# Hyena and RG-LRU mixing block, product-key expert layer, final norm

A Trainium2 kernel in Tile, and a series of changes to it. Each change is traced through the code, then its result is given.

`front` normalises the input, runs a chain of weight projections on TensorE and interleaves with them, as Python generators, the filter network, the Hyena convolution and the `rglru` recurrence. Each fp32 operand of the large products is split into two fp16 halves, and `mm3` adds three of their products in PSUM. `proj` writes one `pp` tile and then evacuates the previous one, while weights stream through `wf` and `wh` buffers ahead of use. `peer` selects experts, runs 128 expert rows through both tables, accumulates in eight `ob` banks, and applies the last norm before the stores. Slots of tagged pools and the tracked reads and writes of tiles order the engines.

## The inputs

The reference program's inputs, by name, type and shape:

~~~text
x: float32 [1, 512, 1024]
meta: float32 [16, 1024]
g_final: float32 [1024]
g_mix: float32 [1, 1024]
w_in: float32 [1, 1024, 5632]
b_gate: float32 [1, 2048]
hy_conv_w: float32 [1, 3, 1536]
hy_conv_b: float32 [1, 1536]
hy_w1: float32 [1, 33, 64]
hy_b1: float32 [1, 64]
hy_w2: float32 [1, 64, 64]
hy_b2: float32 [1, 64]
hy_w3: float32 [1, 64, 1024]
hy_b3: float32 [1, 1024]
hy_freq: float32 [1, 2, 64]
hy_skip: float32 [1, 512]
hy_out: float32 [1, 512, 1024]
rg_conv_w: float32 [1, 2, 4, 1024]
rg_conv_b: float32 [1, 2, 1024]
rg_gate_w: float32 [1, 2, 2, 8, 128, 128]
rg_gate_b: float32 [1, 2, 2, 1024]
rg_lambda: float32 [1, 2, 1024]
rg_out: float32 [1, 1024, 1024]
w_out: float32 [1, 1024, 1024]
g_ffn: float32 [1, 1024]
peer_wq: float32 [1, 1024, 2048]
peer_keys: float32 [1, 8, 2, 128, 128]
peer_u: float32 [1, 16384, 1024]
peer_v: float32 [1, 16384, 1024]
~~~

## The kernel

This version passes the check below. Parts that the changes do not touch are left out, as marked.

~~~python
import math
from contextlib import ExitStack
import numpy as np
import concourse.bass as bass
import concourse.tile as tile
from concourse import mybir
F32 = mybir.dt.float32
F16 = mybir.dt.float16
U32 = mybir.dt.uint32
AF = mybir.ActivationFunctionType
OP = mybir.AluOpType
AX = mybir.AxisListType
PSUM = bass.MemoryType.PSUM
DRAM = bass.MemoryType.DRAM
D = 1024
SEQ = 512
META = 16
L = SEQ + META
HL = L // 2
EPS = 1e-6
D_HY = 512
FFN = 64
NK = 128
TOPK = 16
MAGIC = 12582912.0
FN = 5
FC = 106
NF = FN * FC
EC = 88
NCAND = 50
TG = 64
TD = SEQ - TG
CH = 16
NCH = TD // CH
S_N = 64.0
S_W = 2048.0
S_K = 1024.0
S_C = 64.0
S_E = 16.0
S_Y = 4.0
S_YH = 16.0
S_HO = 1024.0
S_XC = 32.0
S_RGW = 512.0
S_YR = 16.0
S_M = 32.0
S_KEY = 512.0
S_G = 4096.0
S_P = 64.0
S_V = 128.0
VEC = {}
# ... lines 52 to 56 left out
NVEC = _o
class Kernel:
    def __init__(self, ctx, tc, a, out, dbg=None):
        self.ctx, self.tc, self.nc, self.a, self.out = ctx, tc, tc.nc, a, out
        self.dbg = dbg
        self.keep = ctx.enter_context(tc.tile_pool(name="keep", bufs=1))
        self.wp = ctx.enter_context(tc.tile_pool(name="wp", bufs=1))
        self.jobs = []
        self.loaded = {}
        self.ready = {}
        self.nl = 0
        self.evac = None
        self.nr = 0
    def dump(self, name, ap):
        if self.dbg is not None and name in self.dbg:
            self.nc.sync.dma_start(self.dbg[name], ap)
    def split(self, hi, lo, src, s):
        self.nc.scalar.activation(hi, src, AF.Copy, scale=s)
        self.nc.vector.scalar_tensor_tensor(lo, src, s, hi, op0=OP.mult, op1=OP.subtract)
    def mm3(self, ps, lh, ll, rh, rl, first, last):
        mm = self.nc.tensor.matmul
        mm(ps, lh, rh, start=first, stop=False)
        mm(ps, lh, rl, start=False, stop=False)
        mm(ps, ll, rh, start=False, stop=last)
    WF = 3
    RGP = 0.95
    WH = 4
    def w_load(self, upto):
        while self.nl <= min(upto, len(self.jobs) - 1):
            src, s, n, dst = self.jobs[self.nl]
            t = self.wp.tile([128, D], F32, name="wf", bufs=self.WF)
            self.nc.sync.dma_start(t[:, :n], src)
            self.loaded[self.nl] = t
            self.nl += 1
    def w_prep(self, upto):
        while self.nr <= min(upto, len(self.jobs) - 1):
            i = self.nr
            self.w_load(i)
            src, s, n, dst = self.jobs[i]
            t = self.loaded.pop(i)
            if dst is None:
                h = self.wp.tile([128, 2, D], F16, name="wh", bufs=self.WH)
                hi, lo = h[:, 0, :n], h[:, 1, :n]
                self.ready[i] = h
            else:
                hi, lo = dst()
                self.ready[i] = None
            self.split(hi, lo, t[:, :n], s)
            self.nr += 1
            self.w_load(i + self.WF)
    def w_get(self, i):
        self.w_prep(i + self.WH - 2)
        return self.ready.pop(i)
    def rsqrt_mean(self, pool, ps, n, y):
        nc = self.nc
        halves = 2 if n > 512 else 1
        ms = pool.tile([128, n], F32, name="ms")
        t = pool.tile([128, n], F32, name="rt")
        msv = ms.rearrange("p (h w) -> p h w", h=halves)
        nc.vector.tensor_scalar(msv, ps[:, :halves, :n // halves], 1.0 / D, EPS, op0=OP.mult, op1=OP.add)
        nc.scalar.activation(y, ms, AF.Abs_reciprocal_sqrt)
        nc.vector.scalar_tensor_tensor(t, ms, -0.5, y, op0=OP.mult, op1=OP.mult)
        nc.vector.tensor_tensor(t, t, y, OP.mult)
        nc.vector.scalar_tensor_tensor(y, t, 1.5, y, op0=OP.add, op1=OP.mult)
    def norm_apply(self, pool, tag, x, g, rs, dst, n):
        nc = self.nc
        prev = None
        for c in range(9):
            if c < 8:
                nt = pool.tile([128, n], F32, name="nt_" + g, tag=tag, bufs=2)
                nc.vector.scalar_tensor_tensor(nt, x(c), self.vec(g, c), rs, op0=OP.mult, op1=OP.mult)
                nc.scalar.activation(dst[:, 0, c, :], nt, AF.Copy, scale=S_N)
            if prev is not None:
                nc.vector.scalar_tensor_tensor(dst[:, 1, c - 1, :], prev, S_N, dst[:, 0, c - 1, :],
                                               op0=OP.mult, op1=OP.subtract)
            prev = nt
    def vec(self, name, i=0, n=1):
        o, c = VEC[name]
        return self.vt[:, o + i:o + i + n]
    def sin_args(self, pool, ps, bias, freq):
        nc = self.nc
        arg = pool.tile([FFN, L], F32, name="arg", tag="arg", bufs=2)
        kk = pool.tile([FFN, L], F32, name="kk", tag="arg", bufs=2)
# ... lines 140 to 150 left out
    def filter_mlp(self, p, psum, layer, hs, h1, h2):
        nc = self.nc
        o = L
        lhs, rhs, dst = ((hs[:33, o:o + FFN], hs[:33, :L], h1), (hs[:FFN, o + FFN:o + 2 * FFN], h1, h2[:FFN, :]))[layer]
        b = o + 2 * FFN + layer
        ps = psum.tile([128, 2, 512], F32, name="ps_f", tag="pg")
        for h in range(2):
            nc.tensor.matmul(ps[:FFN, h, :HL], lhs, rhs[:, h * HL:(h + 1) * HL], start=True, stop=True)
        yield
        arg = self.sin_args(p, ps[:FFN, :, :HL], hs[:FFN, b:b + 1], hs[:FFN, b + 2:b + 3])
        yield
        nc.scalar.activation(dst, arg, AF.Sin)
    def filter_taps(self, p, psum, w3, h2, pq, dec):
        nc, a = self.nc, self.a
        wf = p.tile([FFN + 1, D_HY], F32, name="w3f")
# ... lines 166 to 168 left out
        def mms(j):
            n = min(FC, L - j * FC)
            ps = psum.tile([128, 2, 512], F32, name="ps_k", tag="pg")
            for h in range(2):
                nc.tensor.matmul(ps[:n, h, :], h2[:, j * FC:j * FC + n], w3[:, h * D_HY:(h + 1) * D_HY],
                                 start=True, stop=True)
            return ps
        def taps(j, ps):
            n = min(FC, L - j * FC)
            for s in range(2):
                kp = p.tile([FC, D_HY], F32, name="kp", bufs=4)
# ... lines 180 to 198 left out
    def filter_dft(self, p, psum, hy, pq, kri):
        nc, a = self.nc, self.a
        kcs = []
        def load(f):
            if f < FN:
                kc = p.tile([FC, 2, 2, FN, FC], F16, name="kc", bufs=3)
                nc.sync.dma_start(kc, a["kdft"][f])
                kcs.append(kc)
# ... lines 207 to 209 left out
        for f in range(FN):
            load(f + 2)
            kc = kcs[f]
            ps = psum.tile([128, 2, 512], F32, name="ps_kf", tag="pg")
# ... lines 214 to 218 left out
            kr = hy.tile([FC, 2, D_HY], F32, name="kri", tag="kr", bufs=FN + 1)
# ... lines 220 to 222 left out
    def flush_evac(self):
        if self.evac is not None:
            f, self.evac = self.evac, None
            f()
    def proj(self, psum, full, evac, bg=()):
        nc = self.nc
        w = self.w_get(self.wi)
        self.wi += 1
        ps = psum.tile([128, 2, 512], F32, name="ps_p", tag="pp")
        n = self.n
        for c in range(8):
            lh, ll = w[:, 0, c * 128:(c + 1) * 128], w[:, 1, c * 128:(c + 1) * 128]
            if full:
                for x, y in ((lh, 0), (lh, 1), (ll, 0)):
                    for h in range(2):
                        nc.tensor.matmul(ps[:, h, :HL], x, n[:, y, c, h * HL:(h + 1) * HL],
                                         start=(c == 0 and x is lh and y == 0), stop=(c == 7 and x is ll))
            else:
                self.mm3(ps[:, 0, :], lh, ll, n[:, 0, c, META:], n[:, 1, c, META:], c == 0, c == 7)
        self.flush_evac()
        self.evac = lambda: evac(ps)
        for g in bg:
            next(g, None)
    def front(self, xt, acc):
        nc, tc, a, keep = self.nc, self.tc, self.a, self.keep
        ctx = ExitStack()
        psum = ctx.enter_context(tc.tile_pool(name="psf", bufs=2, space=PSUM))
        fr = ctx.enter_context(tc.tile_pool(name="fr", bufs=1))
        jobs = self.jobs
        w_in = a["w_in"]
        def add(src, s, n=D, dst=None):
            jobs.append((src, s, n, dst))
# ... lines 255 to 269 left out
            def d(i=i):
                v = p3["rgw"].rearrange("p s u j -> p s (u j)")
                return v[:, 0, i * D:(i + 1) * D], v[:, 1, i * D:(i + 1) * D]
# ... lines 273 to 295 left out
        self.vt = keep.tile([128, NVEC], F32, name="vt")
        self.ones = keep.tile([128, 128], F32, name="ones")
        nc.gpsimd.memset(self.ones, 1.0)
        n = fr.tile([128, 2, 8, L], F16, name="n", tag="n")
        self.n = n
        y_hy = fr.tile([128, 2, 4, SEQ], F16, name="y_hy")
        p2 = ctx.enter_context(ExitStack())
        hy = p2.enter_context(tc.tile_pool(name="hy", bufs=1))
        kri = []
        pf = ctx.enter_context(ExitStack())
        fp = pf.enter_context(tc.tile_pool(name="filt", bufs=1, side="right"))
        hs = fp.tile([FFN + 1, L + 2 * FFN + 4], F32, name="hs")
# ... lines 308 to 312 left out
        self.ident = keep.tile([128, 128], F32, name="ident")
        nc.sync.dma_start(self.ident, a["ident"])
        for name, shape, dt in (("iota", [128, 128], F16), ("iof", [128, NCAND], F32), ("sel", [128, 2, 128], F32),
                                ("fold", [128, TG], F32)):
            t = keep.tile(shape, dt, name=name)
            nc.gpsimd.dma_start(t, a[name])
            setattr(self, name, t)
        h1 = fp.tile([FFN, L], F32, name="h1")
        h2 = fp.tile([FFN + 1, L], F32, name="h2")
        pq = fp.tile([FC, 2, 2, FN, D_HY], F16, name="pq")
        dec = fp.tile([FC, FN, D_HY], F32, name="dec")
        w3 = fp.tile([FFN + 1, 2 * D_HY], F32, name="w3")
        nc.sync.dma_start(w3, a["hy_small"][:, L + 2 * FFN + 4:])
        nc.sync.dma_start(dec, a["dec"])
        nc.gpsimd.memset(h2[FFN:FFN + 1, :], 1.0)
        mlp = [self.filter_mlp(fp, psum, i, hs, h1, h2) for i in range(2)]
        next(mlp[0])
        next(mlp[0])
        with tc.tile_pool(name="nrm", bufs=1, side="right") as np_:
            pn = psum.tile([128, 2, 512], F32, name="ps_n", tag="pp")
            sq = None
            for c in range(8):
                t = np_.tile([128, L], F32, name="sq", bufs=4)
                nc.scalar.activation(t, xt[:, c, :], AF.Square)
                if c in (4, 6):
                    sq = t
                    continue
                if c > 4:
                    nc.vector.tensor_tensor(sq, sq, t, OP.add)
                    t = sq
                for h in range(2):
                    nc.tensor.matmul(pn[:, h, :HL], self.ones, t[:, h * HL:(h + 1) * HL], start=c == 0, stop=c == 7)
            self.w_prep(0)
            rs = np_.tile([128, L], F32, name="rs")
            self.rsqrt_mean(np_, pn, L, rs)
            next(mlp[0], None)
            next(mlp[1])
            self.norm_apply(np_, "nt", lambda c: xt[:, c, :], 'g_mix', rs, n, L)
            self.w_prep(1)
        self.dump("n", n)
        self.wi = 0
        u = hy.tile([128, 4, L], F32, name="u")
        def conv3(ps, blk, dst, lo):
            pad = hy.tile([128, L + 2], F32, name="pad", bufs=2)
            nc.gpsimd.memset(pad[:, 0:1], 0.0)
            nc.gpsimd.memset(pad[:, L + 1:L + 2], 0.0)
            nc.scalar.activation(pad[:, 1:L + 1].rearrange("p (h w) -> p h w", h=2), ps[:, :, :HL], AF.Copy,
                                 scale=1.0 / (S_N * S_W))
            m = L - lo
            nc.scalar.activation(dst, pad[:, 1 + lo:1 + lo + m], AF.Identity, scale=self.vec('hy_conv_w', 12 + blk),
                                 bias=self.vec('hy_conv_b', blk))
            for j in (0, 2):
                nc.vector.scalar_tensor_tensor(dst, pad[:, j + lo:j + lo + m], self.vec('hy_conv_w', 12 * j + blk), dst,
                                               op0=OP.mult, op1=OP.add)
        bg = self.filter_taps(fp, psum, w3, h2, pq, dec)
        dft = self.filter_dft(fp, psum, hy, pq, kri)
        for i in range(4):
            pair = {}
            def ev_v(ps, i=i, pair=pair):
                pair["v"] = hy.tile([128, L], F32, name="vv", bufs=2)
                conv3(ps, 8 + i, pair["v"], 0)
            def ev_x(ps, i=i, pair=pair):
                xx = hy.tile([128, L], F32, name="xx", bufs=2)
                conv3(ps, 4 + i, xx, 0)
                nc.vector.tensor_tensor(u[:, i, :], pair["v"], xx, OP.mult)
            self.proj(psum, True, ev_v, (bg,) if i else (mlp[1],))
            self.proj(psum, True, ev_x, (bg,) if i else (mlp[1],))
# ... lines 380 to 382 left out
        self.dump("u", u)
        for _ in bg:
            pass
        for _ in dft:
            pass
        pf.close()
        rx = ctx.enter_context(tc.tile_pool(name="rx", bufs=1, side="right"))
        xctx = ctx.enter_context(ExitStack())
        x0 = xctx.enter_context(tc.tile_pool(name="x0p", bufs=1, side="right")).tile([128, 4, SEQ], F32, name="x0")
        sp = self.small_params()
        bg = self.hyena_conv(psum, hy, u, x0, kri, y_hy)
        for i in range(4):
            self.proj(psum, True, lambda ps, i=i: conv3(ps, i, x0[:, i, :], META), (bg, sp))
        gelus = []
        def ev_gelu(ps):
            t = rx.tile([128, SEQ], F32, name="gg", bufs=8)
            nc.scalar.activation(t, ps[:, 0, :], AF.Gelu_apprx_tanh, scale=1.0 / (S_N * S_W))
            gelus.append(t)
# ... lines 401 to 410 left out
        l3 = ctx.enter_context(tc.tile_pool(name="l3", bufs=1))
        rgw = l3.tile([128, 2, 32, 128], F16, name="rgw")
        p3["rgw"] = rgw
        y_rg = l3.tile([128, 2, 8, SEQ], F16, name="y_rg")
        with tc.tile_pool(name="ru", bufs=1, side="right") as ru:
            rgx = {}
            gts = [[], []]
            def ev_r(ps, h):
                t = ru.tile([128, L + 6], F32, name="rgx", bufs=4)
                nc.gpsimd.memset(t[:, 0:3], 0.0)
                nc.gpsimd.memset(t[:, L + 3:L + 6], 0.0)
                nc.scalar.activation(t[:, 3:L + 3].rearrange("p (h w) -> p h w", h=2), ps[:, :, :HL], AF.Copy,
                                     scale=1.0 / (S_N * S_W))
                rgx[h] = t
            def ev_g(ps, o):
                t = l3.tile([128, SEQ], F32, name="ga", bufs=8) if o < 8 else \
                    rx.tile([128, SEQ], F32, name="gb", tag="gg", bufs=8)
                nc.scalar.activation(t, ps[:, 0, :], AF.Tanh, scale=0.5 / (S_N * S_W), bias=self.hbg[:, o:o + 1])
                gts[o // 8].append(t)
            bg = self.rglru(ru, psum, rgx, gelus, rgw, y_rg)
            for i, (kind, o) in enumerate(seq):
                if i == 2:
# ... lines 433 to 435 left out
                b = (bg,) if i and int(i * self.RGP) > int((i - 1) * self.RGP) else ()
                if kind == "r":
                    self.proj(psum, True, lambda ps, o=o: ev_r(ps, o), b)
                else:
                    self.proj(psum, False, lambda ps, o=o: ev_g(ps, o), b)
            self.flush_evac()
            for _ in bg:
                pass
        self.dump("yrg", y_rg)
        mp = ctx.enter_context(tc.tile_pool(name="mp", bufs=1, side="right"))
        mg = fr.tile([128, 2, 8, SEQ], F16, name="mg", tag="n")
        for i in range(8):
            wh = self.w_get(self.wi)
            self.wi += 1
            ph = psum.tile([128, 2, 512], F32, name="ps_hy", tag="pp")
            for c in range(4):
                self.mm3(ph[:, 0, :], wh[:, 0, c * 128:(c + 1) * 128], wh[:, 1, c * 128:(c + 1) * 128],
                         y_hy[:, 0, c, :], y_hy[:, 1, c, :], c == 0, c == 3)
            wr = self.w_get(self.wi)
            self.wi += 1
            for c in range(8):
                self.mm3(ph[:, 1, :], wr[:, 0, c * 128:(c + 1) * 128], wr[:, 1, c * 128:(c + 1) * 128],
                         y_rg[:, 0, c, :], y_rg[:, 1, c, :], c == 0, c == 7)
            ma = mp.tile([128, SEQ], F32, name="ma", bufs=2)
            mb = mp.tile([128, SEQ], F32, name="mb", bufs=2)
            nc.vector.scalar_tensor_tensor(ma, gts[0][i], 1.0, ph[:, 0, :], op0=OP.add, op1=OP.mult)
            nc.vector.scalar_tensor_tensor(mb, gts[1][i], 1.0, ph[:, 1, :], op0=OP.add, op1=OP.mult)
            nc.vector.scalar_tensor_tensor(ma, ma, (S_W * S_YR) / (S_HO * S_YH), mb, op0=OP.mult, op1=OP.add)
            self.split(mg[:, 0, i, :], mg[:, 1, i, :], ma, 0.5 * S_M / (S_W * S_YR))
        self.dump("mg", mg)
        sq, qs = {}, None
        for i in range(8):
            w = self.w_get(self.wi)
            self.wi += 1
            ps = psum.tile([128, 2, 512], F32, name="ps_o", tag="pp")
            for c in range(8):
                self.mm3(ps[:, 0, :], w[:, 0, c * 128:(c + 1) * 128], w[:, 1, c * 128:(c + 1) * 128],
                         mg[:, 0, c, :], mg[:, 1, c, :], c == 0, c == 7)
            if 2 <= i <= 6:
                nc.vector.tensor_tensor(qs, qs, sq.pop(i - 1), OP.add)
            nc.vector.scalar_tensor_tensor(acc[:, i, :], ps[:, 0, :], 1.0 / (S_M * S_W), xt[:, i, META:],
                                           op0=OP.mult, op1=OP.add)
            sq[i] = mp.tile([128, SEQ], F32, name="sq2", bufs=4)
            nc.scalar.activation(sq[i], acc[:, i, :], AF.Square)
            if i == 0:
                qs = sq.pop(0)
        pn = psum.tile([128, 2, 512], F32, name="ps_n2", tag="pg")
        for k, t in enumerate((qs, sq[6], sq[7])):
            nc.tensor.matmul(pn[:, 0, :], self.ones, t, start=k == 0, stop=k == 2)
        self.rs2 = keep.tile([128, SEQ], F32, name="rs2")
        self.rsqrt_mean(mp, pn, SEQ, self.rs2)
        self.dump("acc", acc)
        ctx.close()
    def small_params(self):
        nc, keep = self.nc, self.keep
        self.hbg = keep.tile([128, 16], F32, name="hbg")
        nc.vector.tensor_scalar(self.hbg, self.vec('b_gate', 0, 16), 0.5, None, op0=OP.mult)
        self.hrb = keep.tile([128, 32], F32, name="hrb")
        nc.vector.tensor_scalar(self.hrb, self.vec('rg_gate_b', 0, 32), 0.5, None, op0=OP.mult)
        yield
        lam = self.vec('rg_lambda', 0, 16)
        def t16(name):
            return keep.tile([128, 16], F32, name=name)
        ab, th, num, den, z, z2, s = (t16("sp%d" % i) for i in range(7))
        nc.vector.tensor_scalar(ab, lam, -1.0, None, op0=OP.mult)
        nc.vector.tensor_tensor(ab, ab, lam, OP.max)
# ... lines 502 to 529 left out
    def hyena_conv(self, psum, hy, u, x0, kri, y_hy):
        nc, tc, a = self.nc, self.tc, self.a
        with tc.tile_pool(name="hc", bufs=1, side="right") as p:
            ud = p.tile([EC, 2, 2, 3, NF], F16, name="ud")
            nc.sync.dma_start(ud, a["udft"])
            iv = p.tile([FC, 2, 2, FN, HL], F16, name="iv")
            nc.sync.dma_start(iv, a["idft"])
            eo = p.tile([EC, 2, 2, 3, D_HY], F16, name="eo")
            fold = []
            for i in range(4):
                f = p.tile([128, 2, HL], F32, name="fold", bufs=4)
# ... lines 541 to 544 left out
            def tr(s, j):
                pt = psum.tile([128, 2, 512], F32, name="ps_t", tag="pg")
                for i in range(4):
                    nc.tensor.transpose(pt[:EC, 0, i * 128:(i + 1) * 128], fold[i][:, s, j * EC:(j + 1) * EC],
                                        self.ident)
                return lambda: self.split(eo[:, s, 0, j, :], eo[:, s, 1, j, :], pt[:EC, 0, :], S_E)
            ri = []
            def fwd(f):
                ps = psum.tile([128, 2, 512], F32, name="ps_u", tag="pg")
# ... lines 554 to 558 left out
                def post():
                    t = p.tile([FC, 4, D_HY], F32, name="yt", bufs=1)
# ... lines 561 to 568 left out
                    rf = hy.tile([FC, 2, 2, D_HY], F16, name="ri", tag="kr", bufs=FN + 1)
# ... lines 570 to 574 left out
            def inv(i):
                cs = slice(i * 128, (i + 1) * 128)
                ps = psum.tile([128, 2, 512], F32, name="ps_y", tag="pg")
# ... lines 578 to 581 left out
                def post():
                    ye = p.tile([128, HL], F32, name="ye", bufs=1)
                    yv = p.tile([128, SEQ], F32, name="yv", bufs=1)
# ... lines 585 to 621 left out
    def rglru(self, p, psum, rgx, gelus, rgw, y_rg):
        nc = self.nc
        units = [(h, d) for h in range(8) for d in range(2)]
        def conv(h, d):
            xc = p.tile([128, L], F32, name="xc", bufs=4)
            x = rgx[h]
            w0 = 32 * d
            def sh(j):
                o = 3 - j if d == 0 else 3 + j
                return x[:, o:o + L]
            nc.scalar.activation(xc, sh(0), AF.Identity, scale=self.vec('rg_conv_w', w0 + h),
                                 bias=self.vec('rg_conv_b', d * 8 + h))
            for j in (1, 2, 3):
                nc.vector.scalar_tensor_tensor(xc, sh(j), self.vec('rg_conv_w', w0 + j * 8 + h), xc,
                                               op0=OP.mult, op1=OP.add)
            return xc
        def gates(h, d, xs):
            out = []
            for g in range(2):
                ps = psum.tile([128, 2, 512], F32, name="ps_g", tag="pg")
                un = d * 16 + g * 8 + h
                lh, ll = rgw[:, 0, un, :], rgw[:, 1, un, :]
                for wi, (w, y) in enumerate(((lh, 0), (lh, 1), (ll, 0))):
                    for hf in range(2):
                        nc.tensor.matmul(ps[:, hf, :HL], w, xs[:, y, hf * HL:(hf + 1) * HL],
                                         start=wi == 0, stop=wi == 2)
                out.append(ps)
            return out
        def acts(h, d, ps):
            th = []
            for g in range(2):
                un = d * 16 + g * 8 + h
                t = p.tile([128, L], F32, name="th", bufs=3)
                nc.scalar.activation(t.rearrange("p (h w) -> p h w", h=2), ps[g][:, :, :HL], AF.Tanh,
                                     scale=0.5 / (S_XC * S_RGW), bias=self.hrb[:, un:un + 1])
                th.append(t)
            return th
        def unit(h, d, xc, th):
            dh = d * 8 + h
            av = p.tile([128, L], F32, name="av", bufs=5)
            tv = p.tile([128, L], F32, name="tv", bufs=5)
            ix = p.tile([128, L], F32, name="ix", bufs=5)
            nc.scalar.activation(av, th[0], AF.Exp, scale=self.spn[:, dh:dh + 1], bias=self.spn[:, dh:dh + 1])
            nc.scalar.activation(tv, th[0], AF.Tanh, scale=self.sp4[:, dh:dh + 1], bias=self.sp4[:, dh:dh + 1])
            nc.vector.scalar_tensor_tensor(ix, th[1], 1.0, xc, op0=OP.add, op1=OP.mult)
            a2 = p.tile([128, L], F32, name="a2", tag="th", bufs=3)
            nc.scalar.activation(a2, av, AF.Square)
            nc.vector.scalar_tensor_tensor(tv, a2, 1.0, tv, op0=OP.add, op1=OP.mult)
            return av, tv, ix
        def batch(h0, us):
            for n, (av, tv, ix) in enumerate(us):
                nc.scalar.activation(tv, tv, AF.Sqrt, scale=0.25)
                e = 0 if n % 2 == 0 else L - 1
                nc.gpsimd.memset(tv[:, e:e + 1], 0.5)
            out = []
            for k in range(2):
                hs = []
                for d in range(2):
                    av, tv, ix = us[2 * k + d]
                    nc.vector.tensor_tensor(ix, ix, tv, OP.mult)
                    hh = p.tile([128, L], F32, name="hh", bufs=3)
                    r = slice(None) if d == 0 else slice(L - 1, None, -1)
                    nc.vector.tensor_tensor_scan(hh[:, r], av[:, r], ix[:, r], 0.0, OP.mult, OP.add)
                    hs.append(hh)
                s = hs[0][:, META:]
                nc.vector.tensor_tensor(s, s, hs[1][:, META:], OP.add)
                nc.vector.tensor_tensor(s, s, gelus[h0 + k], OP.mult)
                yield
                self.split(y_rg[:, 0, h0 + k, :], y_rg[:, 1, h0 + k, :], s, S_YR)
        xc = {0: conv(*units[0])}
        yield
        gp, xq = {}, {}
        us = []
        bat = None
        n = len(units)
        for k in range(n + 2):
            th = acts(*units[k - 2], gp.pop(k - 2)) if k >= 2 else None
            if 1 <= k <= n:
                gp[k - 1] = gates(*units[k - 1], xq.pop(k - 1))
            if k < n:
                xq[k] = p.tile([128, 2, L], F16, name="xs", bufs=2)
                self.split(xq[k][:, 0, :], xq[k][:, 1, :], xc[k], S_XC)
            if k >= 2:
                us.append(unit(*units[k - 2], xc.pop(k - 2), th))
            if k + 1 < n:
                xc[k + 1] = conv(*units[k + 1])
            if bat is not None and next(bat, 0) == 0:
                bat = None
            if len(us) == 4:
                bat = batch(units[k - 5][0], us)
                us = []
            yield
        if bat is not None:
            for _ in bat:
                yield
    def pull(self, dve, act):
        b = self.bud
        b[0] = min(b[0], 0.0) + dve
        b[1] = min(b[1], 0.0) + act
        while min(b) > 0 and self.bgq:
            c = next(self.bgq[0], None)
            if c is None:
                self.bgq.pop(0)
            elif c == 0:
                break
            else:
                d, a = c if isinstance(c, tuple) else (c, 0.0)
                b[0] -= d
                b[1] -= a
    def peer(self, acc):
        nc, tc, a = self.nc, self.tc, self.a
        ctx = ExitStack()
        dr = ctx.enter_context(tc.tile_pool(name="dr", bufs=1, space=DRAM))
        gd = dr.tile([NCH, 128, 128, CH], F32, name="gd")
        sd = dr.tile([64, 128, 2, TD], F32, name="sd")
        xp = ctx.enter_context(tc.tile_pool(name="xp", bufs=1))
        self.xp = xp
        ks = xp.tile([128, 2, 16, 128], F16, name="ks")
        self.ksv = ks.rearrange("p s u j -> p s (u j)")
        w0, u0, v0 = self.w0, self.u0, self.v0
        x2 = xp.tile([128, 2, 8, SEQ], F16, name="x2")
        self.x2 = x2
        sctx = ctx.enter_context(ExitStack())
        psum = sctx.enter_context(tc.tile_pool(name="pss", bufs=1, space=PSUM))
        rctx = ctx.enter_context(ExitStack())
        sp = rctx.enter_context(tc.tile_pool(name="sp", bufs=1, side="right"))
        self.norm_apply(sp, "eq", lambda c: acc[:, c, :], 'g_ffn', self.rs2, x2, SEQ)
        self.dump("x2", x2)
        tv = xp.tile([128, 4, 16, TOPK], F32, name="tv")
        ti = xp.tile([128, 4, 16, TOPK], U32, name="ti")
        iota, iof, sel, fold = self.iota, self.iof, self.sel, self.fold
        qctx = ctx.enter_context(ExitStack())
        qp = qctx.enter_context(tc.tile_pool(name="qp", bufs=1))
        self.bgq = []
        def scores(h):
            t = qp.tile([128, 2, 4, 128], F32, name="sc", bufs=4)
            for pr in range(2):
                ps = psum.tile([128, 512], F32, name="ps_s", tag="t", bufs=2)
                hp = 2 * h + pr
                for tt in range(4):
                    ts = slice(tt * 128, (tt + 1) * 128)
                    self.mm3(ps[:, ts], q[hp][:, 0, ts], q[hp][:, 1, ts], ks[:, 0, hp, :], ks[:, 1, hp, :],
                             True, True)
                nc.scalar.activation(t[:, pr], ps.rearrange("p (a b) -> p a b", a=4), AF.Copy,
                                     scale=1.0 / (S_N * S_KEY))
            return t
        def half_topk(h, t):
            for pr in range(2):
                for tt in (3, 0, 1, 2):
                    hp = 2 * h + pr
                    self.top16(qp, t[:, pr, tt, :], tv[:, tt, hp, :], ti[:, tt, hp, :], 128)
                    yield 1.3
        q = {}
        self.bud = [0.0, 0.0]
        for i in range(16):
            w = self.w_get(w0 + i + (2 if i >= 4 else 0))
            ps = psum.tile([128, 512], F32, name="ps_q", tag="s", bufs=3)
# ... lines 779 to 786 left out
            q[i] = qp.tile([128, 2, SEQ], F16, name="q", bufs=4)
            self.split(q[i][:, 0, :], q[i][:, 1, :], ps, 1.0 / S_W)
            if i >= 3:
                self.pull(3.2, 3.2)
        def last():
            yield from half_topk(7, scores(7))
            qctx.close()
            self.dump("tv", tv)
            self.dump("ti", ti)
# ... lines 796 to 804 left out
        def gload(b):
            if b < 16:
                gin[b] = vp.tile([128, NCH, 8, CH], F32, name="gin", bufs=2)
                nc.sync.dma_start(gin[b], gd[:, :, 8 * b:8 * b + 8, :].rearrange("c p e t -> p c e t"))
        def sload(b):
            if b < 64:
                sin[b] = vp.tile([128, 2, TD], F32, name="sin", bufs=4)
                nc.sync.dma_start(sin[b], sd[b])
        def pprep(e):
            if e >= 128:
                return
            if e % 8 == 0:
                gload(e // 8 + 1)
            if e % 2 == 0:
                sload(e // 2 + 3)
            f = vp.tile([128, TD], F32, name="pf", bufs=2)
            nc.vector.tensor_tensor(f.rearrange("p (c t) -> p c t", c=NCH),
                                    sin[e // 2][:, e % 2, :].rearrange("p (c t) -> p c t", c=NCH),
                                    gin[e // 8][:, :, e % 8, :], OP.mult)
            pt[e] = vp.tile([128, 2, TD], F16, name="pt", bufs=4)
            nc.scalar.activation(pt[e][:, 0, :], f, AF.Copy)
            nc.vector.tensor_tensor(pt[e][:, 1, :], f, pt[e][:, 0, :], OP.subtract)
        gs = {}
        def gelu(e, ps):
            if e % 2 == 0:
                gs[0] = xp.tile([128, 2, TD], F32, name="gs", bufs=3)
            nc.scalar.activation(gs[0][:, e % 2, :], ps[:, :TD], AF.Gelu_apprx_tanh, scale=1.0 / (S_N * S_W))
            if e % 2 == 1:
                self.dq.append((sd[e // 2], gs[0]))
        prev, credit = None, 0.0
        def spill():
            while self.dq:
                nc.sync.dma_start(*self.dq.pop(0))
        for e in range(128):
            w = self.w_get(u0 + e)
            spill()
            ps = psum.tile([128, 512], F32, name="ps_e", tag="s", bufs=3)
# ... lines 842 to 848 left out
            credit = min(credit + self.GRATE, 1.0)
            if credit >= 1.0 and self.gidx is not None and self.gq:
                self.gstep()
                self.bud[0] -= 1.2
                credit -= 1.0
            if vp is None and (route not in self.bgq or e == self.ROUTED):
# ... lines 855 to 858 left out
                vp = ctx.enter_context(tc.tile_pool(name="vp", bufs=1, side="right"))
                e0 = e
                for b in range(3):
                    sload(b)
            elif vp is not None and e == e0 + 1:
                gload(0)
            elif vp is not None and e == e0 + self.VLAG:
                pprep(0)
                pprep(1)
        gelu(127, prev)
        spill()
        sctx.close()
        po = ctx.enter_context(tc.tile_pool(name="pso", bufs=1, space=PSUM))
        ob = [po.tile([128, SEQ], F32, name="ob%d" % c, tag="ob%d" % c) for c in range(8)]
        credit = 0.0
        rate = (2 * TG + 5 - self.gsteps) / 118
        def vmm(c, w, pp, first, last):
            self.mm3(ob[c][:, :TD], w[:, 0, c * 128:(c + 1) * 128], w[:, 1, c * 128:(c + 1) * 128],
                     pp[:, 0, :], pp[:, 1, :], first, last)
        for e in range(128 - self.VT):
            pprep(e + 2)
            w = self.w_get(v0 + e)
            pp = pt.pop(e)
            for c in range(8):
                vmm(c, w, pp, e == 0, False)
            credit += rate
            while credit >= 1.0 and self.gq:
                self.gstep()
                credit -= 1.0
            if e == 120:
                assert not self.gq
                for c in range(8):
                    nc.tensor.matmul(ob[c][:, TD:], self.acc2[:, c * 128:(c + 1) * 128], fold, start=False, stop=False,
                                     skip_group_check=True)
        wl = []
        for e in range(128 - self.VT, 128):
            pprep(e + 2)
            wl.append((self.w_get(v0 + e), pt.pop(e)))
        fin = ctx.enter_context(tc.tile_pool(name="fin", bufs=1))
        sq, pn, qs = {}, None, None
        ones = self.ones
        for c in range(8):
            for k, (w, pp) in enumerate(wl):
                vmm(c, w, pp, False, k == self.VT - 1)
            if c == 7:
                pn = po.tile([128, SEQ], F32, name="pn", tag="ob0")
                nc.tensor.matmul(pn, ones, qs, start=True, stop=False)
                nc.tensor.matmul(pn, ones, sq[6], start=False, stop=False)
            nc.vector.scalar_tensor_tensor(acc[:, c, :], ob[c], 1.0 / (S_P * S_V), acc[:, c, :],
                                           op0=OP.mult, op1=OP.add)
            if 2 <= c <= 6:
                nc.vector.tensor_tensor(qs, qs, sq.pop(c - 1), OP.add)
            sq[c] = fin.tile([128, SEQ], F32, name="sq3", bufs=4)
            nc.scalar.activation(sq[c], acc[:, c, :], AF.Square)
            if c == 0:
                qs = sq.pop(0)
        nc.tensor.matmul(pn, ones, sq[7], start=False, stop=True)
        rs = fin.tile([128, SEQ], F32, name="rs3")
        self.rsqrt_mean(fin, pn[:, None, :], SEQ, rs)
        for c in range(8):
            o = fin.tile([128, SEQ], F32, name="o", bufs=8)
            nc.vector.scalar_tensor_tensor(o, acc[:, c, :], self.vec('g_final', c), rs, op0=OP.mult, op1=OP.mult)
            nc.sync.dma_start(self.out[c * 128:(c + 1) * 128, :], o)
        ctx.close()
    VT = 3
    PACE = (3.8, 3.8)
    ROUTED = 121
    VLAG = 4
    NA = 4
    NZ = 2
    NB = 0
    GRATE = 0.45
    LAG = 4
    GB = 4
    def gstep(self):
        self.gsteps += 1
        if next(self.gq[0], None) is None:
            self.gq.pop(0)
    def gather(self, table, j):
        r = self.xp.tile([128, D], F32, name="rows", bufs=self.GB)
        self.nc.gpsimd.indirect_dma_start(out=r, out_offset=None, in_=table,
                                          in_offset=bass.IndirectOffsetOnAxis(ap=self.gidx[:, j:j + 1], axis=0))
        return r
    def gather_setup(self, psum, sel, ef, w):
        nc, xp = self.nc, self.xp
        self.gg2 = xp.tile([128, TG], F32, name="gg2")
        self.dots = xp.tile([128, TG], F32, name="dots")
        self.xn = xp.tile([128, D], F32, name="xn")
        ps = psum.tile([128, 512], F32, name="ps_gi", tag="t", bufs=2)
# ... lines 948 to 952 left out
        gidx = xp.tile([128, TG], U32, name="gidx")
        nc.vector.tensor_copy(gidx, ps[:, 0:64])
        nc.vector.tensor_copy(self.gg2, ps[:, 64:128])
        xg = xp.tile([128, 8, 2, TG], F32, name="xg", tag="acc2")
# ... lines 957 to 960 left out
        for b in range(2):
            pt = psum.tile([128, 512], F32, name="ps_xn", tag="t", bufs=2)
# ... lines 963 to 969 left out
    def gather_u(self):
# ... lines 971 to 973 left out
        junk = self.xp.tile([128, D], F32, name="junk", tag="acc2")
# ... lines 975 to 983 left out
    def gather_v(self):
        nc = self.nc
        self.acc2 = self.xp.tile([128, D], F32, name="acc2", tag="acc2")
# ... lines 987 to 998 left out
    def top16(self, p, s, v, ix, n):
        nc = self.nc
        s2 = p.tile([128, 128], F32, name="s2", bufs=2)
        nc.vector.max(v[:, 0:8], s)
        nc.vector.match_replace(s2[:, :n], v[:, 0:8], s, -3.0e38)
        nc.vector.max_index(ix[:, 0:8], v[:, 0:8], s)
        nc.vector.max(v[:, 8:16], s2[:, :n])
        nc.vector.max_index(ix[:, 8:16], v[:, 8:16], s2[:, :n])
    def routing(self, p, psum, tv, ti, iota, iof, sel, gd):
        nc = self.nc
        eT = {}
        def select(tt):
            idx = p.tile([128, 16, TOPK], F32, name="idx")
# ... lines 1012 to 1014 left out
            cd = p.tile([128, 8, NCAND], F32, name="cd")
            py = p.tile([128, 8, NCAND], F32, name="py")
# ... lines 1017 to 1028 left out
            cv = p.tile([128, 8, TOPK], F32, name="cv")
            ci = p.tile([128, 8, TOPK], U32, name="ci")
# ... lines 1031 to 1033 left out
            cif = p.tile([128, 8, TOPK], F32, name="cif")
            nc.vector.tensor_copy(cif, ci)
            ef = p.tile([128, 128], F32, name="ef")
            efv = ef.rearrange("p (h k) -> p h k", h=8)
            for h in range(8):
                eq = p.tile([128, TOPK, NCAND], F32, name="eq", bufs=2)
# ... lines 1040 to 1047 left out
            e12 = p.tile([128, 2, 128], F32, name="e12")
# ... lines 1049 to 1051 left out
            t = p.tile([128, 8, TOPK], F32, name="sm_t")
            w = p.tile([128, 8, TOPK], F32, name="sm_w")
            z = p.tile([128, 8], F32, name="sm_z")
# ... lines 1055 to 1068 left out
            pt = psum.tile([128, 512], F32, name="ps_r", tag="t", bufs=2)
# ... lines 1070 to 1072 left out
            et = p.tile([128, 4, 128], F32, name="et", bufs=2)
            gh = p.tile([128, 128], F16, name="gh", bufs=2)
# ... lines 1075 to 1090 left out
        def flush():
            if evac:
                evac.pop(0)()
            if not pend:
                return
            b, oh = pend.pop(0)
            ps = psum.tile([128, 4, 128], F32, name="ps_gt", tag="gt", bufs=3)
            for k in range(4):
                nc.tensor.matmul(ps[:, k, :], oh[:, k, 0, :], oh[:, k, 1, :], start=True, stop=False)
                nc.tensor.matmul(ps[:, k, :], oh[:, k, 0, :], oh[:, k, 2, :], start=False, stop=True)
            def ev():
                c, o = divmod(4 * b, CH)
                if o == 0:
                    st[c] = p.tile([128, 128, CH], F32, name="stg", bufs=3)
                nc.scalar.activation(st[c][:, :, o:o + 4].rearrange("p e t -> p t e"), ps, AF.Copy, scale=S_P / S_G)
                if o == CH - 4:
                    self.dq.append((gd[c].rearrange("p e t -> p (e t)"), st.pop(c).rearrange("p e t -> p (e t)")))
            evac.append(ev)
        def tokens(tt, na=self.NA):
            et = eT[tt]
            t0, n = TOK[tt]
            for b in range(n // 4):
                oh = p.tile([128, 4, 3, 128], F16, name="oh", bufs=self.LAG + 2)
                if na:
                    ab = p.tile([128, self.NA, 128], F16, name="ab", bufs=2)
# ... lines 1116 to 1119 left out
                if self.NB:
                    b1 = p.tile([128, 128], F16, name="b1", bufs=2)
# ... lines 1122 to 1142 left out
        TOK = {0: (0, 128), 1: (128, 128), 2: (256, 128), 3: (384, TD - 384)}
# ... lines 1144 to 1162 left out
        while late:
            o2, k, b1, et2, t = late.pop(0)
            for s in range(2):
                nc.scalar.activation(o2[:, k, 1 + s, :], b1, AF.Copy, scale=et2[:, 2 + s, t:t + 1])
# ... lines 1167 to 1169 left out
def build(tc, a, out, dbg=None, stop=None):
    with ExitStack() as ctx:
        k = Kernel(ctx, tc, a, out, dbg)
        ctx.enter_context(tc.manual_schedule())
        xt = k.keep.tile([128, 8, L], F32, name="xt")
        acc = xt[:, :, META:]
        k.front(xt, acc)
        if stop == "front":
            return
        k.peer(acc)
def _hl(m, s):
    m = np.asarray(m, np.float64) * s
    hi = m.astype(np.float16)
    return hi, (m - hi.astype(np.float64)).astype(np.float16)
def constants():
# ... lines 1185 to 1189 left out
    kd = np.zeros((FC, 2, 2, FN, NF), np.float16)
    for s, fn in enumerate((np.cos, np.sin)):
        m = fn(n[:, None] * w[None, :]) * ok
        for r, v in enumerate(_hl(m, S_C)):
            kd[:, s, r] = v.reshape(FN, FC, NF).transpose(1, 0, 2)
    c["kdft"] = np.ascontiguousarray(kd.reshape(FC, 2, 2, FN, FN, FC).transpose(4, 0, 1, 2, 3, 5))
    m = np.arange(HL) + 0.5
    ud = np.zeros((EC, 2, 2, 3, NF), np.float16)
    iv = np.zeros((FC, 2, 2, FN, HL), np.float16)
# ... lines 1199 to 1232 left out
    def cols(v):
        return np.ascontiguousarray(v.reshape(-1, 128).T)
    a["ht"] = np.ascontiguousarray(h.T.reshape(8, 128, L).transpose(1, 0, 2))
    a["vecs"] = np.concatenate([cols(i[k]) for k in VEC], axis=1)
    def lhs(w):
        k, m = w.shape
        return np.ascontiguousarray(
            w.reshape(k // 128, 128, m // 128, 128).transpose(2, 1, 0, 3).reshape(m // 128, 128, k))
# ... lines 1241 to 1252 left out
    def rows(v):
        return np.concatenate([v, np.zeros((FFN + 1 - v.shape[0], v.shape[1]), v.dtype)], axis=0)
# ... lines 1255 to 1261 left out
def kernel(**inputs):
# ... lines 1263 to 1267 left out
    for name, v in arrays.items():
        args[name] = nc.dram_tensor("in_" + name, v.shape, mybir.dt.from_np(v.dtype), kind="ExternalInput").ap()
    out = nc.dram_tensor("out_0", (D, SEQ), F32, kind="ExternalOutput").ap()
# ... lines 1271 to 1276 left out
~~~

## The check

Each version is built for the chip and then run in the instruction-level simulator with its race detector on. The run must end, and the outputs must be finite and agree with the reference within bounds. A version can fail by a data race (a PSUM bank conflict among them), a semaphore race, a deadlock, NaN or inf, wrong values, a read of memory that it has not written, or a refusal by the build. The simulator fills memory that was never written with NaN and refuses most reads of bytes that still belong to an earlier tile. Tile gives a tile its slot at its first write; tiles of one tag take their slots in the order in which the code first writes them, while other ready work may be reordered; a deadlock over slots is found when the kernel is built.

## Change 1, to the kernel above

~~~diff
--- before.py
+++ after.py
@@ -107,6 +107,14 @@
     def w_get(self, i):
         self.w_prep(i + self.WH - 2)
         return self.ready.pop(i)
+    def sumsq(self, pool, ps, x, n, c):
+        nc = self.nc
+        halves = 2 if n > 512 else 1
+        w = n // halves
+        sq = pool.tile([128, n], F32, name="sq", bufs=2)
+        nc.scalar.activation(sq, x, AF.Square)
+        for h in range(halves):
+            nc.tensor.matmul(ps[:, h, :w], self.ones, sq[:, h * w:(h + 1) * w], start=c == 0, stop=c == 7)
     def rsqrt_mean(self, pool, ps, n, y):
         nc = self.nc
         halves = 2 if n > 512 else 1
@@ -330,18 +338,8 @@
         next(mlp[0])
         with tc.tile_pool(name="nrm", bufs=1, side="right") as np_:
             pn = psum.tile([128, 2, 512], F32, name="ps_n", tag="pp")
-            sq = None
             for c in range(8):
-                t = np_.tile([128, L], F32, name="sq", bufs=4)
-                nc.scalar.activation(t, xt[:, c, :], AF.Square)
-                if c in (4, 6):
-                    sq = t
-                    continue
-                if c > 4:
-                    nc.vector.tensor_tensor(sq, sq, t, OP.add)
-                    t = sq
-                for h in range(2):
-                    nc.tensor.matmul(pn[:, h, :HL], self.ones, t[:, h * HL:(h + 1) * HL], start=c == 0, stop=c == 7)
+                self.sumsq(np_, pn, xt[:, c, :], L, c)
             self.w_prep(0)
             rs = np_.tile([128, L], F32, name="rs")
             self.rsqrt_mean(np_, pn, L, rs)
@@ -349,6 +347,8 @@
             next(mlp[1])
             self.norm_apply(np_, "nt", lambda c: xt[:, c, :], 'g_mix', rs, n, L)
             self.w_prep(1)
+            for _ in mlp[1]:
+                pass
         self.dump("n", n)
         self.wi = 0
         u = hy.tile([128, 4, L], F32, name="u")
@@ -375,8 +375,8 @@
                 xx = hy.tile([128, L], F32, name="xx", bufs=2)
                 conv3(ps, 4 + i, xx, 0)
                 nc.vector.tensor_tensor(u[:, i, :], pair["v"], xx, OP.mult)
-            self.proj(psum, True, ev_v, (bg,) if i else (mlp[1],))
-            self.proj(psum, True, ev_x, (bg,) if i else (mlp[1],))
+            self.proj(psum, True, ev_v, (bg,) if i else ())
+            self.proj(psum, True, ev_x, (bg,) if i else ())
             if i == 1:
                 next(dft)
         self.flush_evac()
@@ -471,17 +471,11 @@
             for c in range(8):
                 self.mm3(ps[:, 0, :], w[:, 0, c * 128:(c + 1) * 128], w[:, 1, c * 128:(c + 1) * 128],
                          mg[:, 0, c, :], mg[:, 1, c, :], c == 0, c == 7)
-            if 2 <= i <= 6:
-                nc.vector.tensor_tensor(qs, qs, sq.pop(i - 1), OP.add)
+            if i:
+                self.sumsq(mp, pn, acc[:, i - 1, :], SEQ, i - 1)
             nc.vector.scalar_tensor_tensor(acc[:, i, :], ps[:, 0, :], 1.0 / (S_M * S_W), xt[:, i, META:],
                                            op0=OP.mult, op1=OP.add)
-            sq[i] = mp.tile([128, SEQ], F32, name="sq2", bufs=4)
-            nc.scalar.activation(sq[i], acc[:, i, :], AF.Square)
-            if i == 0:
-                qs = sq.pop(0)
-        pn = psum.tile([128, 2, 512], F32, name="ps_n2", tag="pg")
-        for k, t in enumerate((qs, sq[6], sq[7])):
-            nc.tensor.matmul(pn[:, 0, :], self.ones, t, start=k == 0, stop=k == 2)
+        self.sumsq(mp, pn, acc[:, 7, :], SEQ, 7)
         self.rs2 = keep.tile([128, SEQ], F32, name="rs2")
         self.rsqrt_mean(mp, pn, SEQ, self.rs2)
         self.dump("acc", acc)
@@ -880,7 +874,8 @@
             w = self.w_get(v0 + e)
             pp = pt.pop(e)
             for c in range(8):
-                vmm(c, w, pp, e == 0, False)
+                self.mm3(ob[c][:, :TD], w[:, 0, c * 128:(c + 1) * 128], w[:, 1, c * 128:(c + 1) * 128],
+                         pp[:, 0, :], pp[:, 1, :], e == 0, e == 127)
             credit += rate
             while credit >= 1.0 and self.gq:
                 self.gstep()
~~~

The change factors the sum of squares into `sumsq`, which `front` now calls for both norms without allocating `ps_n2`, drains `mlp[1]` before the projections, and inlines `vmm` in the main loop of `peer`. Two things are to be checked: whether the `pn` that the second norm accumulates into still owns its `pp` slot, and whether `h2` is complete before `filter_taps` reads it.

`pn` is made once in `front`, as `ps_n` with `tag="pp"`, in a pool with `bufs=2`. Its first write is in the first norm, and its last read is `self.rsqrt_mean(mp, pn, SEQ, self.rs2)`. A slot returns only after its tile's last access, so `pn` keeps one `pp` slot and `ps_p`, `ps_hy` and `ps_o` take turns in the other. `proj` issues matmuls before `self.flush_evac()`, but that evacuation needs no later matmul and runs off TensorE, so it frees the slot they wait for. In the second norm `start=c == 0` clears the written bits of bank 0 and overwrites its 512 columns, as the Trainium skill's page "PSUM — Partial Sum Buffer" describes. No first-norm value is read.

`filter_mlp` has three stages: the `ps_f` matmuls, `sin_args`, and the `AF.Sin` write. `next(mlp[1])` issues the first and `for _ in mlp[1]:` the other two, which fill `h2[:FFN, :]`; a memset fills row `FFN`. `filter_taps` is first resumed at `i` = 1, so all 65 rows precede its reads.

Verdict: it passes the check.

Result: the version passed the check.

## Change 2, to the kernel above

~~~diff
--- before.py
+++ after.py
@@ -375,8 +375,8 @@
                 xx = hy.tile([128, L], F32, name="xx", bufs=2)
                 conv3(ps, 4 + i, xx, 0)
                 nc.vector.tensor_tensor(u[:, i, :], pair["v"], xx, OP.mult)
-            self.proj(psum, True, ev_v, (bg,) if i else (mlp[1],))
-            self.proj(psum, True, ev_x, (bg,) if i else (mlp[1],))
+            self.proj(psum, True, ev_v, (bg,) if i else ())
+            self.proj(psum, True, ev_x, (bg,) if i else ())
             if i == 1:
                 next(dft)
         self.flush_evac()
~~~

The change stops passing `mlp[1]` as background work to the first two `proj` calls, which now run with none. Two things are to be checked: whether every row of `h2` that the matmuls of `filter_taps` read has been written by then, and whether the `ps_f` tile that `mlp[1]` has filled gives back its `pg` slot to later tiles.

`h2` has `FFN + 1` = 65 rows. `nc.gpsimd.memset(h2[FFN:FFN + 1, :], 1.0)` writes row 64. Rows 0 to 63 have one writer, `nc.scalar.activation(dst, arg, AF.Sin)` in `filter_mlp` with `layer` 1, and it stands behind two `yield` lines, so the generator must be resumed three times. `front` resumes it once, by `next(mlp[1])`, which issues only the `ps_f` matmuls. The two `proj` calls at `i` = 0 were the second and third resumptions, and both now pass `()`. No other printed line advances `mlp[1]`. From `i` = 1 on `bg` is `filter_taps`, whose `mms` takes `h2[:, j * FC:j * FC + n]` as an operand, all 65 rows. Sixty-four of them were never written, and the read is refused there.

The `ps_f` tile of `mlp[1]` holds one of two `pg` slots. Its only accesses are its two matmuls, since `sin_args` is never reached. A release waits only for accesses that were issued, so the slot returns after the second matmul. The fault is the unwritten `h2`.

Verdict: it reads memory that it has not written, or goes out of bounds.

Result: the version read memory that it had not written, or went out of bounds.

~~~text
RuntimeError: Attempt to read data for sbuf tensor h2_105 (id: 21) accessed memory that's partially uninitialized
~~~

## Change 3, on top of change 1

~~~diff
--- before.py
+++ after.py
@@ -79,7 +79,6 @@
         mm(ps, lh, rl, start=False, stop=False)
         mm(ps, ll, rh, start=False, stop=last)
     WF = 3
-    RGP = 0.95
     WH = 4
     def w_load(self, upto):
         while self.nl <= min(upto, len(self.jobs) - 1):
@@ -347,8 +346,6 @@
             next(mlp[1])
             self.norm_apply(np_, "nt", lambda c: xt[:, c, :], 'g_mix', rs, n, L)
             self.w_prep(1)
-            for _ in mlp[1]:
-                pass
         self.dump("n", n)
         self.wi = 0
         u = hy.tile([128, 4, L], F32, name="u")
@@ -433,7 +430,7 @@
                     self.w_prep(rgw_job)
                 if i == 3:
                     self.wi += 4
-                b = (bg,) if i and int(i * self.RGP) > int((i - 1) * self.RGP) else ()
+                b = (bg,) if i else ()
                 if kind == "r":
                     self.proj(psum, True, lambda ps, o=o: ev_r(ps, o), b)
                 else:
@@ -463,7 +460,7 @@
             nc.vector.scalar_tensor_tensor(ma, ma, (S_W * S_YR) / (S_HO * S_YH), mb, op0=OP.mult, op1=OP.add)
             self.split(mg[:, 0, i, :], mg[:, 1, i, :], ma, 0.5 * S_M / (S_W * S_YR))
         self.dump("mg", mg)
-        sq, qs = {}, None
+        pn = psum.tile([128, 2, 512], F32, name="ps_n2", tag="pg")
         for i in range(8):
             w = self.w_get(self.wi)
             self.wi += 1
@@ -852,6 +849,7 @@
                 rctx.close()
                 vp = ctx.enter_context(tc.tile_pool(name="vp", bufs=1, side="right"))
                 e0 = e
+                print("ROUTED AT", e)
                 for b in range(3):
                     sload(b)
             elif vp is not None and e == e0 + 1:
@@ -874,8 +872,7 @@
             w = self.w_get(v0 + e)
             pp = pt.pop(e)
             for c in range(8):
-                self.mm3(ob[c][:, :TD], w[:, 0, c * 128:(c + 1) * 128], w[:, 1, c * 128:(c + 1) * 128],
-                         pp[:, 0, :], pp[:, 1, :], e == 0, e == 127)
+                vmm(c, w, pp, e == 0, False)
             credit += rate
             while credit >= 1.0 and self.gq:
                 self.gstep()
@@ -1162,6 +1159,18 @@
         while pend or evac:
             flush()
             yield 0.1, 0.4
+    def final(self, acc):
+        nc, tc = self.nc, self.tc
+        with tc.tile_pool(name="psn", bufs=1, space=PSUM) as psum, tc.tile_pool(name="fin", bufs=1) as p:
+            pn = psum.tile([128, 2, 512], F32, name="pn")
+            for c in range(8):
+                self.sumsq(p, pn, acc[:, c, :], SEQ, c)
+            rs = p.tile([128, SEQ], F32, name="rs3")
+            self.rsqrt_mean(p, pn, SEQ, rs)
+            for c in range(8):
+                o = p.tile([128, SEQ], F32, name="o", bufs=4)
+                nc.vector.scalar_tensor_tensor(o, acc[:, c, :], self.vec('g_final', c), rs, op0=OP.mult, op1=OP.mult)
+                nc.sync.dma_start(self.out[c * 128:(c + 1) * 128, :], o)
 def build(tc, a, out, dbg=None, stop=None):
     with ExitStack() as ctx:
         k = Kernel(ctx, tc, a, out, dbg)
@@ -1172,6 +1181,7 @@
         if stop == "front":
             return
         k.peer(acc)
+        k.final(acc)
 def _hl(m, s):
     m = np.asarray(m, np.float64) * s
     hi = m.astype(np.float16)
~~~

The change gives the second norm its own `ps_n2` tile, removes the loop that drains `mlp[1]`, advances `rglru` at every projection after the first, restores `vmm`, and calls a new `final` after `peer`. Two things are to be checked: whether `h2` is fully written before `filter_taps` reads it, and whether `final` rewrites `out` with the right values, ordered after the stores of `peer`.

In the version it starts from, `mlp[1]` is advanced at two places: `next(mlp[1])`, which issues the `ps_f` matmuls, and the loop `for _ in mlp[1]:`, which issues `sin_args` and then the `AF.Sin` write of `h2[:FFN, :]`. The two `proj` calls at `i` = 0 pass `()`. The change deletes the loop, so the generator rests at its first `yield` for good. What remains written of `h2` is row 64, from the gpsimd memset. `mms` in `filter_taps` reads `h2[:, j * FC:j * FC + n]`, 65 rows by up to 106 columns, so 64 rows of its operand were never written. The read is refused while `front` is still in its Hyena projections.

`final` stands after `k.peer(acc)`, far behind that point. It sums the squares of the same eight `acc` blocks, and stores the same eight 128-row blocks scaled by `g_final` and `rs`, so its values match those of `peer` up to rounding. A write after a write is among the dependencies tracked. The run does not reach this place; the unwritten rows end it first.

Verdict: it reads memory that it has not written, or goes out of bounds.

Result: the version read memory that it had not written, or went out of bounds.

~~~text
RuntimeError: Attempt to read data for sbuf tensor h2_105 (id: 21) accessed memory that's partially uninitialized
~~~

## Change 4, on top of change 1

This one passes the check and is taken as given; later changes start from it.

~~~diff
--- before.py
+++ after.py
@@ -79,7 +79,7 @@
         mm(ps, lh, rl, start=False, stop=False)
         mm(ps, ll, rh, start=False, stop=last)
     WF = 3
-    RGP = 0.95
+    RGP = 1.0
     WH = 4
     def w_load(self, upto):
         while self.nl <= min(upto, len(self.jobs) - 1):
@@ -463,7 +463,7 @@
             nc.vector.scalar_tensor_tensor(ma, ma, (S_W * S_YR) / (S_HO * S_YH), mb, op0=OP.mult, op1=OP.add)
             self.split(mg[:, 0, i, :], mg[:, 1, i, :], ma, 0.5 * S_M / (S_W * S_YR))
         self.dump("mg", mg)
-        sq, qs = {}, None
+        pn = psum.tile([128, 2, 512], F32, name="ps_n2", tag="pg")
         for i in range(8):
             w = self.w_get(self.wi)
             self.wi += 1
@@ -863,13 +863,10 @@
         spill()
         sctx.close()
         po = ctx.enter_context(tc.tile_pool(name="pso", bufs=1, space=PSUM))
-        ob = [po.tile([128, SEQ], F32, name="ob%d" % c, tag="ob%d" % c) for c in range(8)]
+        ob = [po.tile([128, SEQ], F32, name="ob%d" % c) for c in range(8)]
         credit = 0.0
         rate = (2 * TG + 5 - self.gsteps) / 118
-        def vmm(c, w, pp, first, last):
-            self.mm3(ob[c][:, :TD], w[:, 0, c * 128:(c + 1) * 128], w[:, 1, c * 128:(c + 1) * 128],
-                     pp[:, 0, :], pp[:, 1, :], first, last)
-        for e in range(128 - self.VT):
+        for e in range(128):
             pprep(e + 2)
             w = self.w_get(v0 + e)
             pp = pt.pop(e)
@@ -885,37 +882,10 @@
                 for c in range(8):
                     nc.tensor.matmul(ob[c][:, TD:], self.acc2[:, c * 128:(c + 1) * 128], fold, start=False, stop=False,
                                      skip_group_check=True)
-        wl = []
-        for e in range(128 - self.VT, 128):
-            pprep(e + 2)
-            wl.append((self.w_get(v0 + e), pt.pop(e)))
-        fin = ctx.enter_context(tc.tile_pool(name="fin", bufs=1))
-        sq, pn, qs = {}, None, None
-        ones = self.ones
         for c in range(8):
-            for k, (w, pp) in enumerate(wl):
-                vmm(c, w, pp, False, k == self.VT - 1)
-            if c == 7:
-                pn = po.tile([128, SEQ], F32, name="pn", tag="ob0")
-                nc.tensor.matmul(pn, ones, qs, start=True, stop=False)
-                nc.tensor.matmul(pn, ones, sq[6], start=False, stop=False)
             nc.vector.scalar_tensor_tensor(acc[:, c, :], ob[c], 1.0 / (S_P * S_V), acc[:, c, :],
                                            op0=OP.mult, op1=OP.add)
-            if 2 <= c <= 6:
-                nc.vector.tensor_tensor(qs, qs, sq.pop(c - 1), OP.add)
-            sq[c] = fin.tile([128, SEQ], F32, name="sq3", bufs=4)
-            nc.scalar.activation(sq[c], acc[:, c, :], AF.Square)
-            if c == 0:
-                qs = sq.pop(0)
-        nc.tensor.matmul(pn, ones, sq[7], start=False, stop=True)
-        rs = fin.tile([128, SEQ], F32, name="rs3")
-        self.rsqrt_mean(fin, pn[:, None, :], SEQ, rs)
-        for c in range(8):
-            o = fin.tile([128, SEQ], F32, name="o", bufs=8)
-            nc.vector.scalar_tensor_tensor(o, acc[:, c, :], self.vec('g_final', c), rs, op0=OP.mult, op1=OP.mult)
-            nc.sync.dma_start(self.out[c * 128:(c + 1) * 128, :], o)
         ctx.close()
-    VT = 3
     PACE = (3.8, 3.8)
     ROUTED = 121
     VLAG = 4
@@ -1162,6 +1132,18 @@
         while pend or evac:
             flush()
             yield 0.1, 0.4
+    def final(self, acc):
+        nc, tc = self.nc, self.tc
+        with tc.tile_pool(name="psn", bufs=1, space=PSUM) as psum, tc.tile_pool(name="fin", bufs=1) as p:
+            pn = psum.tile([128, 2, 512], F32, name="pn")
+            for c in range(8):
+                self.sumsq(p, pn, acc[:, c, :], SEQ, c)
+            rs = p.tile([128, SEQ], F32, name="rs3")
+            self.rsqrt_mean(p, pn, SEQ, rs)
+            for c in range(8):
+                o = p.tile([128, SEQ], F32, name="o", bufs=4)
+                nc.vector.scalar_tensor_tensor(o, acc[:, c, :], self.vec('g_final', c), rs, op0=OP.mult, op1=OP.mult)
+                nc.sync.dma_start(self.out[c * 128:(c + 1) * 128, :], o)
 def build(tc, a, out, dbg=None, stop=None):
     with ExitStack() as ctx:
         k = Kernel(ctx, tc, a, out, dbg)
@@ -1172,6 +1154,7 @@
         if stop == "front":
             return
         k.peer(acc)
+        k.final(acc)
 def _hl(m, s):
     m = np.asarray(m, np.float64) * s
     hi = m.astype(np.float16)
~~~

## Change 5, on top of change 4

~~~diff
--- before.py
+++ after.py
@@ -79,7 +79,7 @@
         mm(ps, lh, rl, start=False, stop=False)
         mm(ps, ll, rh, start=False, stop=last)
     WF = 3
-    RGP = 1.0
+    RGP = 0.8
     WH = 4
     def w_load(self, upto):
         while self.nl <= min(upto, len(self.jobs) - 1):
@@ -617,7 +617,7 @@
         nc = self.nc
         units = [(h, d) for h in range(8) for d in range(2)]
         def conv(h, d):
-            xc = p.tile([128, L], F32, name="xc", bufs=4)
+            xc = p.tile([128, L], F32, name="xc", bufs=3)
             x = rgx[h]
             w0 = 32 * d
             def sh(j):
@@ -684,25 +684,23 @@
                 self.split(y_rg[:, 0, h0 + k, :], y_rg[:, 1, h0 + k, :], s, S_YR)
         xc = {0: conv(*units[0])}
         yield
-        gp, xq = {}, {}
+        gp = {}
         us = []
         bat = None
-        n = len(units)
-        for k in range(n + 2):
-            th = acts(*units[k - 2], gp.pop(k - 2)) if k >= 2 else None
-            if 1 <= k <= n:
-                gp[k - 1] = gates(*units[k - 1], xq.pop(k - 1))
-            if k < n:
-                xq[k] = p.tile([128, 2, L], F16, name="xs", bufs=2)
-                self.split(xq[k][:, 0, :], xq[k][:, 1, :], xc[k], S_XC)
-            if k >= 2:
-                us.append(unit(*units[k - 2], xc.pop(k - 2), th))
-            if k + 1 < n:
+        for k in range(len(units) + 1):
+            th = acts(*units[k - 1], gp.pop(k - 1)) if k else None
+            if k < len(units):
+                xs = p.tile([128, 2, L], F16, name="xs", bufs=2)
+                self.split(xs[:, 0, :], xs[:, 1, :], xc[k], S_XC)
+                gp[k] = gates(*units[k], xs)
+            if k:
+                us.append(unit(*units[k - 1], xc.pop(k - 1), th))
+            if k + 1 < len(units):
                 xc[k + 1] = conv(*units[k + 1])
             if bat is not None and next(bat, 0) == 0:
                 bat = None
             if len(us) == 4:
-                bat = batch(units[k - 5][0], us)
+                bat = batch(units[k - 4][0], us)
                 us = []
             yield
         if bat is not None:
@@ -852,6 +850,7 @@
                 rctx.close()
                 vp = ctx.enter_context(tc.tile_pool(name="vp", bufs=1, side="right"))
                 e0 = e
+                print("ROUTED AT", e)
                 for b in range(3):
                     sload(b)
             elif vp is not None and e == e0 + 1:
~~~

The change shortens the `rglru` pipeline by one stage, issuing `gates` in the same step as the `xs` split, cuts `xc` to three buffers, and lowers `RGP` to 0.8. Two things are to be checked: whether each `rgx` slot's last `conv` is issued before a later `ev_r` reuses it at this pace, and whether three `xc` slots cover the units alive at once.

`rgx[h]` is last read by unit 2h + 1, at resumption 2h + 2 of `rglru`, so the four slots that are refilled ask for resumptions 2, 4, 6 and 8. An `xc` tile is last read by `unit` one step after its split, before the next `conv`, so three slots suffice. What decides is tag `gg`, with eight slots.

Eight `gg` tiles fill it, and each `gb` needs one back. The readers of `rgx` and `gts` imply 8 + 16 = 24 projections, so the loop gives int(23 × 0.8) = 18 resumptions. The 18th is k = 16, which creates the batch with `h0` = 6. `gelus[6]` is multiplied in the 19th, in the drain after `self.flush_evac()`, behind all eight `gb` writes. Six `gb` tiles take the slots of `gelus[0]` to `gelus[5]`; the seventh waits for `gelus[6]`. That multiply needs `tv` from a ScalarE `AF.Sqrt` standing behind the seventh `gb`. `build` enters `tc.manual_schedule()`, so code order is taken to stand, and the Trainium skill's "PSUM — Partial Sum Buffer" calls ScalarE's queue strict FIFO. The circle closes; unevacuated projections keep both `pp` slots from `ps_hy`, and unsplit weights fill `wf`.

Verdict: it deadlocks.

Result: the version deadlocked.

~~~text
DeadlockException: Deadlock detected!
Tile gb_3526 (needed by I-3527, InstActivation from kernel.py::428) is waiting for a slot of tag 'gg' of pool 'rx' (bufs=8); all of that tag's slots are held by gb_3134, gb_3203, gb_3270, gb_3353, gb_3430, gb_3462, gg_1763, gg_1805.
Tile wf_3579 (needed by I-3580, InstDMACopy from kernel.py::88) is waiting for a slot of tag 'wf' (without tag= or offset=, a tile's tag is its name) of pool 'wp' (bufs=3); all of that tag's slots are held by wf_3403, wf_3435, wf_3499.
Tile ps_hy_3581 (needed by I-3582, InstMatmult from kernel.py::78) is waiting for a slot of tag 'pp' of pool 'psf' (bufs=2); all of that tag's slots are held by ps_p_3437, ps_p_3501.
If the tiles on a line above must be live at the same time, raise bufs= for their tag or give some of them another tag.
[cut]
~~~

## Change 6, on top of change 4

~~~diff
--- before.py
+++ after.py
@@ -617,7 +617,7 @@
         nc = self.nc
         units = [(h, d) for h in range(8) for d in range(2)]
         def conv(h, d):
-            xc = p.tile([128, L], F32, name="xc", bufs=4)
+            xc = p.tile([128, L], F32, name="xc", bufs=3)
             x = rgx[h]
             w0 = 32 * d
             def sh(j):
@@ -684,25 +684,23 @@
                 self.split(y_rg[:, 0, h0 + k, :], y_rg[:, 1, h0 + k, :], s, S_YR)
         xc = {0: conv(*units[0])}
         yield
-        gp, xq = {}, {}
+        gp = {}
         us = []
         bat = None
-        n = len(units)
-        for k in range(n + 2):
-            th = acts(*units[k - 2], gp.pop(k - 2)) if k >= 2 else None
-            if 1 <= k <= n:
-                gp[k - 1] = gates(*units[k - 1], xq.pop(k - 1))
-            if k < n:
-                xq[k] = p.tile([128, 2, L], F16, name="xs", bufs=2)
-                self.split(xq[k][:, 0, :], xq[k][:, 1, :], xc[k], S_XC)
-            if k >= 2:
-                us.append(unit(*units[k - 2], xc.pop(k - 2), th))
-            if k + 1 < n:
+        for k in range(len(units) + 1):
+            th = acts(*units[k - 1], gp.pop(k - 1)) if k else None
+            if k < len(units):
+                xs = p.tile([128, 2, L], F16, name="xs", bufs=2)
+                self.split(xs[:, 0, :], xs[:, 1, :], xc[k], S_XC)
+                gp[k] = gates(*units[k], xs)
+            if k:
+                us.append(unit(*units[k - 1], xc.pop(k - 1), th))
+            if k + 1 < len(units):
                 xc[k + 1] = conv(*units[k + 1])
             if bat is not None and next(bat, 0) == 0:
                 bat = None
             if len(us) == 4:
-                bat = batch(units[k - 5][0], us)
+                bat = batch(units[k - 4][0], us)
                 us = []
             yield
         if bat is not None:
@@ -852,6 +850,7 @@
                 rctx.close()
                 vp = ctx.enter_context(tc.tile_pool(name="vp", bufs=1, side="right"))
                 e0 = e
+                print("ROUTED AT", e)
                 for b in range(3):
                     sload(b)
             elif vp is not None and e == e0 + 1:
~~~

The change issues `gates` in the same step as the `xs` split, so `rglru` runs one stage shorter, and cuts `xc` to three buffers, with `RGP` left as it is. Two things are to be checked: whether the `rgw` blocks that the first `gates` call reads are written before it, and whether each `xc` slot's last reader precedes the `conv` that refills it.

`gates` for unit (0, 0) reads blocks `un` = 0 and 8 of `rgw`. At `RGP` 1.0 resumption s of `rglru` falls in projection s; the first is `conv(*units[0])` and the second is k = 0, so this read comes in projection 2. Four jobs of 1024 columns fill the 32 × 128 columns of `rgw`. They are the four that `self.wi += 4` under `if i == 3:` steps over, so they follow projection 2's own job. `if i == 2:` calls `self.w_prep(rgw_job)`, and `w_get` in that projection asks for two jobs past its own, blocks 0 to 15, so these are prepared before `next(g, None)`. Projection 3's `w_get` goes past the other two jobs before unit (0, 1) reads blocks 16 and 24. Every block is written ahead of its read.

In step k the split reads `xc[k]`, `unit` reads `xc[k - 1]` for the last time into `ix`, and then `conv` writes `xc[k + 1]`. With three slots that write reuses the slot of `xc[k - 2]`, whose last reader was `unit` in step k - 1. Only `xc[k - 1]`, `xc[k]` and `xc[k + 1]` share the tag at once. Each `batch` starts one resumption earlier than before, so the `gg` slots that `gb` needs come back no later.

Verdict: it passes the check.

Result: the version passed the check.
